# End of the GpSimd stream in the expert block: the steps between the optional overflow blocks and the accumulating loads of the expert rows

A Trainium2 kernel in raw Bass, reviewed for correctness before it was run.

## The reference

~~~python
import jax
import jax.numpy as jnp
from jax import lax
import numpy as np
D_MODEL = 1024
BATCH = 1
SEQ = 512
DEPTH = 1
MEM_LEN = 256
N_ATT_HEADS = 8
ATT_HEAD_DIM = 64
ATT_WIDTH = N_ATT_HEADS * ATT_HEAD_DIM
N_RWKV_HEADS = 8
RWKV_HEAD_DIM = 64
RWKV_WIDTH = N_RWKV_HEADS * RWKV_HEAD_DIM
MIX_WIDTH = ATT_WIDTH + RWKV_WIDTH
MOBA_BLOCK = 256
MOBA_TOP_BLOCKS = 3
MOBA_Q_CHUNK = 16
DECAY_LORA = 64
ICLR_LORA = 64
VRES_LORA = 32
GATE_LORA = 128
RWKV_GN_EPS = 64e-5
N_MEM_HEADS = 4
MEM_HEAD_DIM = D_MODEL // N_MEM_HEADS
N_EXPERTS = 32
N_EXPERT_GROUPS = 8
EXPERTS_PER_GROUP = N_EXPERTS // N_EXPERT_GROUPS
TOP_K = 2
D_EXPERT = 512
MOE_ROW_BLOCK = 128
LN_EPS = 1e-5
RMS_EPS = 1e-6
NEG_INF = -1e30
DEEPNORM_ALPHA = (2 * DEPTH) ** 0.25
DEEPNORM_BETA = (8 * DEPTH) ** -0.25
SHIFT_COLS = 3 * RWKV_WIDTH + DECAY_LORA + ICLR_LORA + GATE_LORA
IN_COLS = 3 * ATT_WIDTH + SHIFT_COLS
RWKV_SPLITS = (RWKV_WIDTH, 2 * RWKV_WIDTH, 3 * RWKV_WIDTH, 3 * RWKV_WIDTH + DECAY_LORA, 3 * RWKV_WIDTH + DECAY_LORA + ICLR_LORA)
kernel_name = 'hybrid_moba_rwkv7_moe_deepnorm'
def layer_norm(x, g, b):
    xf = x.astype(jnp.float32)
    mu = jnp.mean(xf, -1, keepdims=True)
    var = jnp.mean(jnp.square(xf - mu), -1, keepdims=True)
    return ((xf - mu) * lax.rsqrt(var + LN_EPS) * g + b).astype(x.dtype)
def alibi_slopes(n_heads):
    return 2.0 ** (-8.0 * jnp.arange(1, n_heads + 1, dtype=jnp.float32) / n_heads)
def token_shift(z):
    return jnp.pad(z, ((0, 0), (1, 0), (0, 0)))[:, :-1]
def moba_attention(q, k, v):
    B, S, H, hd = q.shape
    nb = -(-S // MOBA_BLOCK)
    s_pad = nb * MOBA_BLOCK
    ksel = max(1, min(MOBA_TOP_BLOCKS, nb - 1))
    pad = ((0, 0), (0, 0), (0, s_pad - S), (0, 0))
    qh = jnp.pad(q.transpose(0, 2, 1, 3), pad) * hd ** -0.5
    kh = jnp.pad(k.transpose(0, 2, 1, 3), pad)
    vh = jnp.pad(v.transpose(0, 2, 1, 3), pad)
    kb = kh.reshape(B, H, nb, MOBA_BLOCK, hd)
    vb = vh.reshape(B, H, nb, MOBA_BLOCK, hd)
    kmean = jnp.mean(kb, axis=3)
    slopes = alibi_slopes(H)[None, :, None, None]
    bi = jnp.arange(B)[:, None, None, None]
    hi = jnp.arange(H)[None, :, None, None]
    blk_ids = jnp.arange(nb)
    offs = jnp.arange(MOBA_BLOCK)
    n_sel = ksel * MOBA_BLOCK
    def chunk(start):
        cur = start // MOBA_BLOCK
        pos_q = start + jnp.arange(MOBA_Q_CHUNK)
        qc = lax.dynamic_slice(qh, (0, 0, start, 0), (B, H, MOBA_Q_CHUNK, hd))
        gate = jnp.einsum('bhqd,bhnd->bhqn', qc, kmean)
        gate = jnp.where(blk_ids < cur, gate, NEG_INF)
        _, idx = lax.top_k(gate, ksel)
        valid = jnp.arange(ksel) < cur
        k_sel = kb[bi, hi, idx]
        v_sel = vb[bi, hi, idx]
        s_sel = jnp.einsum('bhqd,bhqnld->bhqnl', qc, k_sel)
        dist_sel = pos_q[:, None, None] - (idx[..., None] * MOBA_BLOCK + offs)
        s_sel = jnp.where(valid[:, None], s_sel - slopes[..., None] * dist_sel, NEG_INF)
        k_own = lax.dynamic_slice(kh, (0, 0, cur * MOBA_BLOCK, 0), (B, H, MOBA_BLOCK, hd))
        v_own = lax.dynamic_slice(vh, (0, 0, cur * MOBA_BLOCK, 0), (B, H, MOBA_BLOCK, hd))
        dist_own = pos_q[:, None] - (cur * MOBA_BLOCK + offs)[None, :]
        s_own = jnp.einsum('bhqd,bhld->bhql', qc, k_own)
        s_own = jnp.where(dist_own >= 0, s_own - slopes * dist_own, NEG_INF)
        logits = jnp.concatenate([s_sel.reshape(B, H, MOBA_Q_CHUNK, n_sel), s_own], axis=-1)
        p = jax.nn.softmax(logits, axis=-1)
        p_sel = p[..., :n_sel].reshape(B, H, MOBA_Q_CHUNK, ksel, MOBA_BLOCK)
        p_own = p[..., n_sel:]
        return (jnp.einsum('bhqnl,bhqnld->bhqd', p_sel, v_sel)
                + jnp.einsum('bhql,bhld->bhqd', p_own, v_own))
    starts = jnp.arange(0, s_pad, MOBA_Q_CHUNK)
    out = lax.map(chunk, starts)
    out = out.transpose(1, 2, 0, 3, 4).reshape(B, H, s_pad, hd)[:, :, :S]
    return out.transpose(0, 2, 1, 3)
def rwkv7_recurrence(r, w, k, v, a, b):
    B, S, H, hd = r.shape
    def step(state, inp):
        r_t, w_t, k_t, v_t, a_t, b_t = inp
        sa = jnp.einsum('bhij,bhj->bhi', state, a_t)
        state = (state * w_t[:, :, None, :] + sa[..., None] * b_t[:, :, None, :]
                 + v_t[..., None] * k_t[:, :, None, :])
        return state, jnp.einsum('bhij,bhj->bhi', state, r_t)
    xs = tuple(t.transpose(1, 0, 2, 3) for t in (r, w, k, v, a, b))
    _, y = lax.scan(step, jnp.zeros((B, H, hd, hd), jnp.float32), xs)
    return y.transpose(1, 0, 2, 3)
def rwkv7_time_mix(r, k, v, zw, za, zg, w0, w_decay_up, a0, w_iclr_up, w_gate_up,
                   k_k, k_a, r_k, lnx_g, lnx_b):
    B, S, _ = r.shape
    H, hd = N_RWKV_HEADS, RWKV_HEAD_DIM
    log_w = -jax.nn.softplus(-(w0 + jnp.tanh(zw) @ w_decay_up)) - 0.5
    decay = jnp.exp(-jnp.exp(log_w))
    a = jax.nn.sigmoid(a0 + za @ w_iclr_up)
    g = jax.nn.sigmoid(zg) @ w_gate_up
    heads = lambda t: t.reshape(B, S, H, hd)
    kk = heads(k * k_k)
    kk = kk * lax.rsqrt(jnp.maximum(jnp.sum(kk * kk, -1, keepdims=True), 1e-24))
    k = heads(k * (1.0 + (a - 1.0) * k_a))
    r, v, a = heads(r), heads(v), heads(a)
    y = rwkv7_recurrence(r, heads(decay), k, v, -kk, kk * a)
    mu = jnp.mean(y, -1, keepdims=True)
    var = jnp.mean(jnp.square(y - mu), -1, keepdims=True)
    y = ((y - mu) * lax.rsqrt(var + RWKV_GN_EPS)).reshape(B, S, RWKV_WIDTH) * lnx_g + lnx_b
    bonus = (jnp.sum(r * k * r_k, -1, keepdims=True) * v).reshape(B, S, RWKV_WIDTH)
    return (y + bonus) * g
def memory_cross_attention(x, mem, w_q, w_kv, w_o):
    B, S, D = x.shape
    q = (x @ w_q).reshape(B, S, N_MEM_HEADS, MEM_HEAD_DIM).astype(jnp.float32)
    kv = (mem @ w_kv).reshape(B, mem.shape[1], 2, N_MEM_HEADS, MEM_HEAD_DIM).astype(jnp.float32)
    s = jnp.einsum('bshd,bmhd->bhsm', q, kv[:, :, 0]) * MEM_HEAD_DIM ** -0.5
    p = jax.nn.softmax(s, axis=-1)
    o = jnp.einsum('bhsm,bmhd->bshd', p, kv[:, :, 1]).reshape(B, S, D).astype(x.dtype)
    return o @ w_o
def route(xf, w_router, b_router):
    s = jax.nn.sigmoid((xf @ w_router).astype(jnp.float32))
    sel = s + b_router.astype(jnp.float32)
    grp = jnp.sum(lax.top_k(sel.reshape(-1, N_EXPERT_GROUPS, EXPERTS_PER_GROUP), 2)[0], -1)
    g_best = jnp.argmax(grp, axis=-1)
    in_grp = (jnp.arange(N_EXPERTS) // EXPERTS_PER_GROUP)[None, :] == g_best[:, None]
    _, e_idx = lax.top_k(jnp.where(in_grp, sel, NEG_INF), TOP_K)
    w = jnp.take_along_axis(s, e_idx, axis=-1)
    return e_idx, w / jnp.sum(w, -1, keepdims=True)
def moe_ffn(xf, e_idx, gate, w_gate, w_up, w_down):
    N, D = xf.shape
    A = N * TOP_K
    eid = e_idx.reshape(-1)
    tok = jnp.repeat(jnp.arange(N), TOP_K)
    gt = gate.reshape(-1)
    order = jnp.argsort(eid)
    eid_s, tok_s, gt_s = eid[order], tok[order], gt[order]
    counts = jnp.bincount(eid, length=N_EXPERTS)
    off = jnp.cumsum(counts) - counts
    pcounts = (counts + MOE_ROW_BLOCK - 1) // MOE_ROW_BLOCK * MOE_ROW_BLOCK
    pend = jnp.cumsum(pcounts)
    poff = pend - pcounts
    dest = poff[eid_s] + (jnp.arange(A) - off[eid_s])
    M = A + N_EXPERTS * MOE_ROW_BLOCK
    n_blk = M // MOE_ROW_BLOCK
    row_tok = jnp.full((M,), N, jnp.int32).at[dest].set(tok_s.astype(jnp.int32))
    row_gate = jnp.zeros((M,), xf.dtype).at[dest].set(gt_s)
    blk_expert = jnp.minimum(jnp.searchsorted(pend, jnp.arange(n_blk) * MOE_ROW_BLOCK, side='right'), N_EXPERTS - 1)
    x_rows = jnp.concatenate([xf, jnp.zeros((1, D), xf.dtype)], 0)[row_tok]
    x_rows = x_rows.reshape(n_blk, MOE_ROW_BLOCK, D)
    def expert_block(args):
        xb, e = args
        h = jax.nn.silu(xb @ w_gate[e]) * (xb @ w_up[e])
        return h @ w_down[e]
    y = lax.map(expert_block, (x_rows, blk_expert)).reshape(M, D)
    return jax.ops.segment_sum(y * row_gate[:, None], row_tok, num_segments=N + 1)[:N]
def setup_inputs(seed: int = 0) -> dict:
    key = jax.random.key(seed)
    ks = iter(jax.random.split(key, 40))
    f32 = jnp.float32
    def nrm(shape, scale):
        return jax.random.normal(next(ks), shape, f32) * scale
    def unif(shape, lo, hi):
        return jax.random.uniform(next(ks), shape, f32, lo, hi)
    beta = DEEPNORM_BETA
    rv = 3 * ATT_WIDTH + 2 * RWKV_WIDTH
    col_scale = (jnp.ones((IN_COLS,), f32).at[2 * ATT_WIDTH:3 * ATT_WIDTH].set(beta)
                 .at[rv:rv + RWKV_WIDTH].set(beta))
    kv_scale = jnp.concatenate([jnp.ones((D_MODEL,), f32), jnp.full((D_MODEL,), beta, f32)])
    dm1 = max(DEPTH - 1, 0)
    return {
        'x': nrm((BATCH, SEQ, D_MODEL), 1.0),
        'mem': nrm((BATCH, MEM_LEN, D_MODEL), 1.0),
        'w_in': nrm((DEPTH, D_MODEL, IN_COLS), D_MODEL ** -0.5) * col_scale,
        'w_in_vres': nrm((dm1, D_MODEL, VRES_LORA), D_MODEL ** -0.5),
        'mu_shift': unif((DEPTH, SHIFT_COLS), 0.0, 1.0),
        'mu_vres': unif((dm1, VRES_LORA), 0.0, 1.0),
        'w0': unif((DEPTH, RWKV_WIDTH), -3.0, 0.0),
        'w_decay_up': nrm((DEPTH, DECAY_LORA, RWKV_WIDTH), 0.5 * DECAY_LORA ** -0.5),
        'a0': nrm((DEPTH, RWKV_WIDTH), 0.1),
        'w_iclr_up': nrm((DEPTH, ICLR_LORA, RWKV_WIDTH), ICLR_LORA ** -0.5),
        'v0': nrm((dm1, RWKV_WIDTH), 0.1),
        'w_vres_up': nrm((dm1, VRES_LORA, RWKV_WIDTH), VRES_LORA ** -0.5),
        'w_gate_up': nrm((DEPTH, GATE_LORA, RWKV_WIDTH), GATE_LORA ** -0.5),
        'k_k': 0.85 + nrm((DEPTH, RWKV_WIDTH), 0.05),
        'k_a': 1.0 + nrm((DEPTH, RWKV_WIDTH), 0.05),
        'r_k': nrm((DEPTH, N_RWKV_HEADS, RWKV_HEAD_DIM), 0.1),
        'lnx_g': 1.0 + nrm((DEPTH, RWKV_WIDTH), 0.05),
        'lnx_b': nrm((DEPTH, RWKV_WIDTH), 0.02),
        'attn_out_g': 1.0 + nrm((DEPTH, ATT_WIDTH), 0.05),
        'w_out': nrm((DEPTH, MIX_WIDTH, D_MODEL), beta * MIX_WIDTH ** -0.5),
        'w_mem_q': nrm((DEPTH, D_MODEL, D_MODEL), D_MODEL ** -0.5),
        'w_mem_kv': nrm((DEPTH, D_MODEL, 2 * D_MODEL), D_MODEL ** -0.5) * kv_scale,
        'w_mem_o': nrm((DEPTH, D_MODEL, D_MODEL), beta * D_MODEL ** -0.5),
        'w_router': nrm((D_MODEL, N_EXPERTS), D_MODEL ** -0.5),
        'b_router': nrm((N_EXPERTS,), 0.01),
        'w_exp_gate': nrm((DEPTH, N_EXPERTS, D_MODEL, D_EXPERT), D_MODEL ** -0.5),
        'w_exp_up': nrm((DEPTH, N_EXPERTS, D_MODEL, D_EXPERT), D_MODEL ** -0.5),
        'w_exp_down': nrm((DEPTH, N_EXPERTS, D_EXPERT, D_MODEL), beta * D_EXPERT ** -0.5),
        'ln_g': 1.0 + nrm((DEPTH, 3, D_MODEL), 0.05),
        'ln_b': nrm((DEPTH, 3, D_MODEL), 0.02),
    }
def reference(x, mem, w_in, w_in_vres, mu_shift, mu_vres, w0, w_decay_up, a0, w_iclr_up,
              v0, w_vres_up, w_gate_up, k_k, k_a, r_k, lnx_g, lnx_b, attn_out_g, w_out,
              w_mem_q, w_mem_kv, w_mem_o, w_router, b_router, w_exp_gate, w_exp_up,
              w_exp_down, ln_g, ln_b):
    B, S, D = x.shape
    f32 = jnp.float32
    v_first = None
    for l in range(DEPTH):
        w_comb = w_in[l] if l == 0 else jnp.concatenate([w_in[l], w_in_vres[l - 1]], axis=1)
        z = x @ w_comb
        att = z[..., :3 * ATT_WIDTH].astype(f32).reshape(B, S, 3, N_ATT_HEADS, ATT_HEAD_DIM)
        o_att = moba_attention(att[:, :, 0], att[:, :, 1], att[:, :, 2])
        o_att = (o_att * lax.rsqrt(jnp.mean(o_att * o_att, -1, keepdims=True) + RMS_EPS)
                 * attn_out_g[l].reshape(N_ATT_HEADS, ATT_HEAD_DIM)).reshape(B, S, ATT_WIDTH)
        zs = z[..., 3 * ATT_WIDTH:3 * ATT_WIDTH + SHIFT_COLS].astype(f32)
        zs = zs + (token_shift(zs) - zs) * mu_shift[l]
        r, kr, vr, zw, za, zg = jnp.split(zs, RWKV_SPLITS, axis=-1)
        if l == 0:
            v_first = vr
        else:
            zv = z[..., 3 * ATT_WIDTH + SHIFT_COLS:].astype(f32)
            zv = zv + (token_shift(zv) - zv) * mu_vres[l - 1]
            vr = vr + (v_first - vr) * jax.nn.sigmoid(v0[l - 1] + zv @ w_vres_up[l - 1])
        o_rwkv = rwkv7_time_mix(r, kr, vr, zw, za, zg, w0[l], w_decay_up[l], a0[l], w_iclr_up[l],
                                w_gate_up[l], k_k[l], k_a[l], r_k[l], lnx_g[l], lnx_b[l])
        mix = jnp.concatenate([o_att, o_rwkv], axis=-1).astype(x.dtype)
        x = layer_norm(DEEPNORM_ALPHA * x + mix @ w_out[l], ln_g[l, 0], ln_b[l, 0])
        x = layer_norm(DEEPNORM_ALPHA * x + memory_cross_attention(x, mem, w_mem_q[l], w_mem_kv[l], w_mem_o[l]),
                       ln_g[l, 1], ln_b[l, 1])
        xf = x.reshape(B * S, D)
        e_idx, gate = route(xf, w_router, b_router)
        y = moe_ffn(xf, e_idx, gate.astype(x.dtype), w_exp_gate[l], w_exp_up[l], w_exp_down[l])
        x = layer_norm(DEEPNORM_ALPHA * x + y.reshape(B, S, D), ln_g[l, 2], ln_b[l, 2])
    return x
_drawn_inputs = setup_inputs
def setup_inputs(seed=0):
    import zlib
    import numpy as np
    out = dict(_drawn_inputs(seed))
    spreads = {}
    factors = {'lnx_b': 3.293, 'a0': 3.931, 'k_k': 2.723, 'lnx_g': 2.779}
    for name, (base, spread) in spreads.items():
        noise = np.random.default_rng([zlib.crc32(name.encode()), seed]).standard_normal(out[name].shape)
        drawn = base * np.exp(spread * noise) if base else spread * noise
        out[name] = jnp.asarray(drawn.astype(out[name].dtype))
    for name, factor in factors.items():
        out[name] = (out[name] * factor).astype(out[name].dtype)
    return out
~~~

## The kernel before

This version passed the check below.

Parts that the change does not touch are left out, as marked.

~~~python
from contextlib import ExitStack
import concourse.bass as bass
from concourse import mybir
ALU = mybir.AluOpType
ACT = mybir.ActivationFunctionType
F32 = mybir.dt.float32
I32 = mybir.dt.int32
U32 = mybir.dt.uint32
AX_X = mybir.AxisListType.X
P = 128
S = 512
D = 1024
KT = D // P
NT = S // P
MEM = 256
MT = MEM // P
H = 8
HD = 64
W = H * HD
NJ = W // P
CH = 64
NC = S // CH
MH = 4
MHD = D // MH
NE = 32
NGRP = 8
EPG = NE // NGRP
DE = 512
FT = DE // P
CAP = 64
TOP_K = 2
OFF = 1 << 12
NEG = -1e30
LN_EPS = 1e-5
RMS_EPS = 1e-6
GN_EPS = 64e-5
ALPHA = 2.0 ** 0.25
DECAY = 0.6065306597126334
ATT0 = 3 * W
SLOT = KT * 512
ROWS = {}
# ... lines 42 to 46 left out
NROWS = _n
def hybrid_decoder_trunk(nc, x, x_t, mem_t, params, w_in, w_decay_up, w_iclr_up, w_gate_up, w_out, w_mem_q, w_mem_kv, w_mem_o, w_router,
                         b_router, w_exp_gate, w_exp_up, w_exp_down, ln_g, ln_b, out):
    ctx = ExitStack()
    with ctx:
        def sb(name, shape, dt=F32):
            return ctx.enter_context(nc.sbuf_tensor(name, shape, dt))
        def sem(name):
            return ctx.enter_context(nc.semaphore(name))
        part_sems = []
        def part_sem(name):
            part_sems.append(nc.alloc_semaphore(name=name))
# ... lines 59 to 67 left out
        tpair = ctx.enter_context(nc.psum_tensor("tpair", [P, 2, 512], F32))
        cpair = ctx.enter_context(nc.psum_tensor("cpair", [P, 2, 512], F32))
        bank = ([tpair[:, i, :] for i in range(2)] + [cpair[:, i, :] for i in range(2)]
                + [ctx.enter_context(nc.psum_tensor(f"bank{i}", [P, 512], F32)) for i in range(4, 8)])
# ... lines 72 to 116 left out
        GL, GK, GR, GV, GAV, GAQ, GAK, GKV, GO, GQ, GMO = 0, 1, 2, 3, 4, 5, 6, 7, 11, 13, 15
# ... lines 118 to 163 left out
        A = ExitStack()
        with A:
            def sa(name, shape, dt=F32):
                return A.enter_context(nc.sbuf_tensor(name, shape, dt))
# ... lines 168 to 177 left out
            with A1:
                def s1(name, shape, dt=F32):
                    return A1.enter_context(nc.sbuf_tensor(name, shape, dt))
# ... lines 181 to 200 left out
                AV_EARLY = 2
# ... lines 202 to 412 left out
            with A2:
                def s2(name, shape, dt=F32):
                    return A2.enter_context(nc.sbuf_tensor(name, shape, dt))
# ... lines 416 to 456 left out
                RPI = 8
                ROUNDS = NC * RPI
                MS = 30
                UNITS = [(q, j) for q in range(NT) for j in range(NJ)]
# ... lines 461 to 530 left out
                with nc.Block() as block:
# ... lines 532 to 979 left out
                    def _(dve):
                        V = nc.vector
# ... lines 982 to 1201 left out
        HALF = SLOT // 2
# ... lines 1203 to 1220 left out
        B = ExitStack()
        with B:
            def sB(name, shape, dt=F32):
                return B.enter_context(nc.sbuf_tensor(name, shape, dt))
# ... lines 1225 to 1397 left out
            xs_rows = nc.dram_tensor("xs_rows", (S, D), F32, kind="Internal").ap()
# ... lines 1399 to 1406 left out
            with nc.Block() as block:
# ... lines 1408 to 1518 left out
                def _(dve):
# ... lines 1520 to 1527 left out
                    dve.wait_ge(t2_full, 2 * NT)
                    nc.vector.tensor_copy(x2T[:, 4:8, (NT - 1) * P:S],
                                          bank[2 * NT - 1][:, :].rearrange("p (k s) -> p k s", k=4))\
                        .then_inc(t2_dve, 1)
                    dve.wait_ge(lg_full, 1)
                    nc.vector.tensor_copy(lg[:, :], bank[0][0:NE, :]).then_inc(lg_read, 1)
                    dve.wait_ge(aff_done, 1)
                    dve.wait_ge(route_consts, 1)
                    V = nc.vector
                    link(dve, V.tensor_tensor(sel[:, :, :], aff[:, :, :], brb[:, :].unsqueeze(1)
                                              .to_broadcast([P, NT, NE]), ALU.add))
                    s4 = sel[:, :, :].rearrange("p t (g i) -> p (t g) i", i=EPG)
                    pr6 = pair[:, :, :, :].rearrange("p t g i -> p (t g) i")
                    V.tensor_tensor(pr6[:, :, 0:3], s4[:, :, 0:3], s4[:, :, 1:4], ALU.add)
                    V.tensor_tensor(pr6[:, :, 3:5], s4[:, :, 0:2], s4[:, :, 2:4], ALU.add)
                    link(dve, V.tensor_tensor(pr6[:, :, 5:6], s4[:, :, 0:1], s4[:, :, 3:4], ALU.add))
                    grp, geq, gsel = (g8[:, i, :, :] for i in range(3))
                    link(dve, V.tensor_reduce(grp, pair[:, :, :, :], AX_X, ALU.max))
                    def first_largest(values, n, tmp_, onehot, wts, m):
                        shape = [P, NT, n]
                        link(dve, V.tensor_reduce(m, values, AX_X, ALU.max))
                        link(dve, V.tensor_tensor(tmp_, values, m.unsqueeze(2).to_broadcast(shape), ALU.is_equal))
                        link(dve, V.tensor_tensor(tmp_, tmp_, wts.unsqueeze(1).to_broadcast(shape), ALU.mult))
                        link(dve, V.tensor_reduce(m, tmp_, AX_X, ALU.max))
                        link(dve, V.tensor_tensor(onehot, tmp_, m.unsqueeze(2).to_broadcast(shape), ALU.is_equal))
                    first_largest(grp, NGRP, geq, gsel, from_last[:, NE - NGRP:NE], t1c[:, 0, :])
                    out_, masked, tmp_ = (sc3[:, i, :, :] for i in range(3))
                    gb = gsel.rearrange("p t g -> p (t g)").unsqueeze(2).to_broadcast([P, NT * NGRP, EPG])
                    as4 = lambda v: v.rearrange("p t (g i) -> p (t g) i", i=EPG)
                    link(dve, V.tensor_scalar(as4(out_), gb, 1.0, -NEG, ALU.subtract, ALU.mult))
                    link(dve, V.tensor_tensor(as4(masked), as4(sel[:, :, :]), gb, ALU.mult))
                    link(dve, V.tensor_tensor(masked, masked, out_, ALU.add))
                    first_largest(masked, NE, tmp_, oh[:, 0, :, :], from_last[:, :], t1c[:, 1, :])
                    link(dve, V.scalar_tensor_tensor(masked, oh[:, 0, :, :], 3 * NEG, masked, ALU.mult, ALU.add))
                    first_largest(masked, NE, tmp_, oh[:, 1, :, :], from_last[:, :], t1c[:, 2, :])
                    V.tensor_tensor(oh[:, 2, :, :], oh[:, 0, :, :], oh[:, 1, :, :], ALU.add).then_inc(oh_done, 1)
                    for k in range(TOP_K):
                        link(dve, V.tensor_tensor(tmp_, oh[:, k, :, :], aff[:, :, :], ALU.mult))
                        link(dve, V.tensor_reduce(wsel[:, k, :], tmp_, AX_X, ALU.add))
                    link(dve, V.tensor_tensor(wsel[:, 2, :], wsel[:, 0, :], wsel[:, 1, :], ALU.add))
                    link(dve, V.reciprocal(wsel[:, 2, :], wsel[:, 2, :]))
                    link(dve, V.tensor_tensor(wsel[:, 0:TOP_K, :], wsel[:, 0:TOP_K, :], wsel[:, 2, :].unsqueeze(1)
                                              .to_broadcast([P, TOP_K, NT]), ALU.mult))
                    wide = [P, TOP_K, NT, NE]
                    V.tensor_tensor(sel_rows[:, :, :, 2, :], oh[:, 0:TOP_K, :, :],
                                    wsel[:, 0:TOP_K, :].unsqueeze(3).to_broadcast(wide), ALU.mult)
                    dve.wait_ge(rk_full, 1)
                    cum = bank[2][:, 0:P].rearrange("p (t e) -> p t e", t=NT)
                    tot = bank[2][:, P:2 * P].rearrange("p (t e) -> p t e", t=NT)
                    offs = sc3[:, 0, :, :]
                    link(dve, V.memset(offs[:, 0, :], 0.0))
                    for t in range(1, NT):
                        link(dve, V.tensor_tensor(offs[:, t, :], tot[:, t - 1, :], offs[:, t - 1, :], ALU.add))
                    link(dve, V.tensor_tensor(rank[:, :, :], cum, offs, ALU.add))
                    link(dve, V.tensor_tensor(ohr[:, :, :, :], oh[:, 0:TOP_K, :, :], rank[:, :, :].unsqueeze(1)
                                              .to_broadcast(wide), ALU.mult))
                    link(dve, V.tensor_reduce(place[:, :], ohr[:, :, :, :].rearrange("p k t e -> p (k t) e"), AX_X,
                                              ALU.add))
                    slots_of(dve, 1)
                    link(dve, V.tensor_tensor(counts[:, :], tot[:, NT - 1, :], offs[:, NT - 1, :], ALU.add))
                    link(dve, V.tensor_reduce(most_f[:, :], counts[:, :], AX_X, ALU.max))
                    link(dve, V.tensor_scalar(blk_f[:, :], thresholds[:, :], most_f[:, 0:1], None, ALU.is_lt))
                    link(dve, V.tensor_reduce(most_f[:, :], blk_f[:, :], AX_X, ALU.add))
                    link(dve, V.tensor_copy(more_i[:, :], most_f[:, :]))
                    table_read(dve, 1)
        LAST = NE - 1
        halfp = sb("halfp", [P, 2])
        tokc = sb("tokc", [P, 1], I32)
        rowc = sb("rowc", [P, 1], I32)
        gatec = sb("gatec", [P, 1])
        xg = sb("xg", [CAP, 3, D])
        xgT = sb("xgT", [P, KT, CAP])
        sil = sb("sil", [CAP, DE])
        hb = sb("hb", [CAP, DE])
        hT = sb("hT", [P, FT, CAP])
        ye = sb("ye", [P, 3, DE])
        comb = sb("comb", [P, NT, 2 * CAP])
        combT = sb("combT", [P, S])
        total = sb("total", [P, NT, 3])
        nmean = sb("nmean", [P, NT])
        eps = sb("eps", [P, 1])
        y_rows = nc.dram_tensor("y_rows", (TOP_K * S * 2, D // 2), F32, kind="Internal").ap()
        n3 = Norm(2)
        xg_zero, ye_zero, zero_out = sem("xg_zero"), sem("ye_zero"), sem("zero_out")
        xg_here = [sem(f"xg_here{s}") for s in range(3)]
        y_out = [sem(f"y_out{s}") for s in range(3)]
        xgt_full, xgt_read, w_read = sem("xgt_full"), sem("xgt_read"), sem("w_read")
        sil_done, h_done = sem("sil_done"), sem("h_done")
        ht_full, ht_read, y_scaled = sem("ht_full"), sem("ht_read"), sem("y_scaled")
        comb_done, comb_full, comb_read = sem("comb_done"), sem("comb_full"), sem("comb_read")
        y_read, acc_full = [sem(f"y_read{i}") for i in range(NT)], sem("acc_full")
        mean_done, square_done, x_scaled = sem("mean_done"), sem("square_done"), sem("x_scaled")
        out_done = sem("out_done")
        f_end, f_cols, f_x, f_out = sem("f_end"), sem("f_cols"), sem("f_x"), sem("f_out")
        f_w = [sem(f"f_w{i}") for i in range(3)]
        f_t, f_xt, f_gu, f_sil, f_h = sem("f_t"), sem("f_xt"), sem("f_gu"), sem("f_sil"), sem("f_h")
        f_ht, f_hr, f_y, f_ys = sem("f_ht"), sem("f_hr"), sem("f_y"), sem("f_ys")
        both = (0, 1)
        y_v = y_rows.rearrange("(k t h) c -> t k (h c)", k=TOP_K, h=2)
        ob = expert_slot(0, 0)[:, 0:NT * D].rearrange("p (t d) -> p t d", t=NT)
        spare = expert_slot(0, 1)[:, 0:2 * D].rearrange("p (b d) -> p b d", b=2)
        acc = ((6, 7), (0, 1), (3, 2), (4, 5))
        def gu_read(eng, e):
            eng.wait_ge(w_read, 4 * e + 2)
        def down_read(eng, e):
            eng.wait_ge(w_read, 4 * e + 4)
        def rows_out(eng):
            for s in range(3):
                eng.wait_ge(y_out[s], 16 * len(range(s, LAST, 3)))
            eng.wait_ge(zero_out, 16)
        def further_blocks(eng, before, body):
            n = eng.value_load(more_i[0:1, 0:1], min_val=0, max_val=S // CAP - 1)
            with eng.If(n > 0):
                before()
                with eng.Fori(1, n + 1) as blk:
                    body(blk)
            return n
        def turn_of(blk, e):
            return blk * NE + e - (NE - 1)
        with nc.Block() as block:
            @block.sync
            def _(sp):
                order = ((0, 0), (1, 0), (0, 1), (1, 1), (2, 0), (2, 1))
                used = (1, 1, 2, 2, 3, 4)
                stream = [(e, j) for e in range(NE) for j in range(6)]
                n3.load(sp)
                for n, (e, j) in enumerate(stream):
                    if e < 3:
                        continue
                    sp.wait_ge(w_read, 4 * (e - 3) + used[j])
                    e_, j_ = stream[n - 4]
                    half_here(sp, e_, *order[j_])
                    load_half(sp, e, *order[j])
                def before():
                    down_read(sp, LAST - 1)
                def body(blk):
                    with sp.Fori(0, NE) as e:
                        sp.wait_ge(f_end, turn_of(blk, e))
                        for i in range(3):
                            sp.dma_start(expert_slot(0, i), expert_w[i][e]).then_inc(f_w[i], 16)
                further_blocks(sp, before, body)
                for t in range(NT):
                    sp.wait_ge(n3.shifted, t + 1)
                    sp.dma_start(out[0, t * P:(t + 1) * P, :], ob[:, t, :]).then_inc(out_done, 16)
                sp.wait_ge(out_done, 16 * NT)
            @block.gpsimd
            def _(pool):
                limit = pool.alloc_register(name="limit")
                limits = pool.alloc_register(name="limits")
                pool.reg_mov(limits, 0)
                zero_i, one_f = halfp[:, 0:1].bitcast(I32), halfp[:, 1:2]
                def below(rows):
                    pool.reg_add(limit, limits, rows - 1)
                    return limit
                def gather(dst, idx):
                    return pool.indirect_dma_start(dst, None, xs_rows[:, :],
                                                   bass.IndirectOffsetOnAxis(idx.bitcast(U32), 0),
                                                   bounds_check=below(S), oob_is_err=False)
                def scatter(idx, src):
                    return pool.indirect_dma_start(y_rows[:, :], bass.IndirectOffsetOnAxis(idx.bitcast(U32), 0),
                                                   src, None, bounds_check=below(TOP_K * S * 2), oob_is_err=False)
                def rows_in(e):
                    if e >= 3:
                        pool.wait_ge(xgt_full, e - 2)
                    gather(xg[:, e % 3, :], tabs[0:CAP, e, 0:1]).then_inc(xg_here[e % 3], 16)
                for s in range(3):
                    pool.memset(xg[:, s, :], 0.0).then_inc(xg_zero, 1)
                    pool.wait_ge(xg_zero, s + 1)
                    rows_in(s)
                pool.memset(ye[:, 2, :], 0.0).then_inc(ye_zero, 1)
                pool.wait_ge(ye_zero, 1)
                scatter(tabs[:, LAST, 1:2], ye[:, 2, :]).then_inc(zero_out, 16)
                pool.memset(eps[:, :], LN_EPS).then_inc(ye_zero, 1)
                pool.memset(halfp[:, 0:1], 0.0).then_inc(f_end, 1)
                pool.memset(halfp[:, 1:2], 1.0).then_inc(ye_zero, 1)
                for e in range(LAST):
                    if e + 3 < NE:
                        rows_in(e + 3)
                    pool.wait_ge(y_scaled, e + 1)
                    scatter(tabs[:, e, 1:2], ye[:, e % 3, :]).then_inc(y_out[e % 3], 16)
                def before():
                    pool.wait_ge(xgt_full, LAST)
                    pool.wait_ge(ye_zero, 3)
                    rows_out(pool)
                def body(blk):
                    with pool.Fori(0, NE) as e:
                        g = turn_of(blk, e)
                        pool.wait_ge(f_end, g)
                        pool.wait_ge(tabs_done, blk + 1)
                        pool.tensor_tensor(tokc[:, :], tabs[:, e, 0:1], zero_i, ALU.add).then_inc(f_cols, 1)
                        pool.tensor_tensor(rowc[:, :], tabs[:, e, 1:2], zero_i, ALU.add).then_inc(f_cols, 1)
                        pool.tensor_tensor(gatec[:, :], tabs[:, e, 2:3].bitcast(F32), one_f, ALU.mult)\
                            .then_inc(f_cols, 1)
                        pool.wait_ge(f_cols, g * 3)
                        gather(xg[:, 0, :], tokc[0:CAP, :]).then_inc(f_x, 16)
                        pool.wait_ge(f_ys, g)
                        scatter(rowc[:, :], ye[:, 0, :]).then_inc(f_out, 16)
                        pool.wait_ge(f_out, g * 16)
                        pool.tensor_tensor(gatec[:, :], one_f, one_f, ALU.mult).then_inc(f_end, 1)
                more = further_blocks(pool, before, body)
                rows_out(pool)
                pool.wait_ge(x_scaled, 1)
                pool.wait_ge(f_end, more * NE + 1)
                for k in range(TOP_K):
                    for t in range(NT):
                        if k:
                            pool.wait_ge(y_read[t], 16 * k)
                        pool.dma_start(x1[:, t, :], y_v[t * P:(t + 1) * P, k, :], accum_op=ALU.add)\
                            .then_inc(y_read[t], 16)
            @block.tensor
            def _(pe):
                def turn(dst, src, first):
                    if first:
                        return nc.tensor.matmul(dst, src, ident[0:CAP, 0:CAP], start=True, stop=True)
                    return nc.tensor.transpose(dst, src, ident[0:CAP, 0:CAP])
                def turned_tokens(s):
                    for k in range(KT):
                        last = turn(bank[0][:, k * CAP:(k + 1) * CAP], xg[:, s, k:D:KT], k == 0)
                    return last
                def turned_hidden():
                    for k in range(FT):
                        last = turn(bank[4][:, k * CAP:(k + 1) * CAP], hb[:, k:DE:FT], k == 0)
                    return last
                def gate_up_terms(s, ks):
                    for k in ks:
                        for m in both:
                            last = nc.tensor.matmul(bank[1 + s][m * CAP:(m + 1) * CAP, :], xgT[:, k, :],
                                                    expert_slot(s, m)[:, k * DE:(k + 1) * DE],
                                                    start=(k == 0), stop=(k == KT - 1))
                    return last
                def down_terms(s, ks):
                    for k in ks:
                        for m in both:
                            o = k * D + m * 512
                            last = nc.tensor.matmul(bank[5][m * CAP:(m + 1) * CAP, :], hT[:, k, :],
                                                    expert_slot(s, 2)[:, o:o + 512],
                                                    start=(k == 0), stop=(k == FT - 1))
                    return last
                def tokens(e):
                    pe.wait_ge(xg_here[e % 3], 16 * (e // 3 + 1))
                    turned_tokens(e % 3).then_inc(xgt_full, 1)
                def gate_up(e):
                    pe.wait_ge(xgt_read, e + 1)
                    for h in range(2):
                        half_here(pe, e, 0, h)
                        half_here(pe, e, 1, h)
                        gate_up_terms(e % 3, range(h * KT // 2, (h + 1) * KT // 2)).then_inc(w_read, 1)
                def down(e):
                    pe.wait_ge(h_done, e + 1)
                    turned_hidden().then_inc(ht_full, 1)
                    pe.wait_ge(ht_read, e + 1)
                    if e:
                        pe.wait_ge(y_scaled, e)
                    for h in range(2):
                        half_here(pe, e, 2, h)
                        down_terms(e % 3, range(h * FT // 2, (h + 1) * FT // 2)).then_inc(w_read, 1)
                tokens(0)
                for e in range(LAST):
                    gate_up(e)
                    if e + 1 < LAST:
                        tokens(e + 1)
                    down(e)
                    if e == 0:
                        pe.wait_ge(comb_done, 1)
                        for t in range(NT):
                            last = nc.tensor.transpose(bank[7][:, t * P:(t + 1) * P], comb[:, t, :], ident[:, :])
                        last.then_inc(comb_full, 1)
                def before():
                    pe.wait_ge(y_scaled, LAST)
                def body(blk):
                    pe.wait_ge(hits_done, blk + 1)
                    table_product(pe)
                    with pe.Fori(0, NE) as e:
                        g = turn_of(blk, e)
                        pe.wait_ge(f_x, g * 16)
                        turned_tokens(0).then_inc(f_t, 1)
                        pe.wait_ge(f_xt, g)
                        pe.wait_ge(f_w[0], g * 16)
                        pe.wait_ge(f_w[1], g * 16)
                        gate_up_terms(0, range(KT)).then_inc(f_gu, 1)
                        pe.wait_ge(f_h, g)
                        turned_hidden().then_inc(f_ht, 1)
                        pe.wait_ge(f_hr, g)
                        pe.wait_ge(f_w[2], g * 16)
                        down_terms(0, range(FT)).then_inc(f_y, 1)
                further_blocks(pe, before, body)
                tokens(LAST)
                gate_up(LAST)
                down(LAST)
                def combined(t):
                    for hf in range(2):
                        c = slice(hf * CAP, (hf + 1) * CAP)
                        last = nc.tensor.matmul(bank[acc[t][hf]][:, :], combT[c, t * P:(t + 1) * P],
                                                ye[c, LAST % 3, :], start=True, stop=True)
                    last.then_inc(acc_full, 1)
                pe.wait_ge(comb_read, 1)
                pe.wait_ge(y_scaled, NE)
                for t in range(NT):
                    combined(t)
            @block.scalar
            def _(act):
                def tokens(e):
                    act.wait_ge(xgt_full, e + 1)
                    nc.scalar.activation(xgT[:, :, :].rearrange("p k c -> p (k c)"), bank[0][:, :], ACT.Copy)\
                        .then_inc(xgt_read, 1)
                def silu(e):
                    gu_read(act, e)
                    nc.scalar.activation(sil[:, :], bank[1 + e % 3][0:CAP, :], ACT.Silu).then_inc(sil_done, 1)
                def scaled(e):
                    if e == 2:
                        act.wait_ge(zero_out, 16)
                    if e >= 3:
                        act.wait_ge(y_out[e % 3], 16 * (e // 3))
                    down_read(act, e)
                    nc.scalar.activation(ye[:, e % 3, :], bank[5][:, :], ACT.Copy,
                                         scale=tabs[:, e, 2:3].bitcast(F32)).then_inc(y_scaled, 1)
                tokens(0)
                for e in range(LAST):
                    silu(e)
                    if e + 1 < LAST:
                        tokens(e + 1)
                    scaled(e)
                    if e == 0:
                        act.wait_ge(comb_full, 1)
                        nc.scalar.activation(combT[:, :], bank[7][:, :], ACT.Copy).then_inc(comb_read, 1)
                def before():
                    rows_out(act)
                def body(blk):
                    with act.Fori(0, NE) as e:
                        g = turn_of(blk, e)
                        act.wait_ge(f_t, g)
                        nc.scalar.activation(xgT[:, :, :].rearrange("p k c -> p (k c)"), bank[0][:, :], ACT.Copy)\
                            .then_inc(f_xt, 1)
                        act.wait_ge(f_gu, g)
                        nc.scalar.activation(sil[:, :], bank[1][0:CAP, :], ACT.Silu).then_inc(f_sil, 1)
                        act.wait_ge(f_y, g)
                        act.wait_ge(f_cols, g * 3)
                        nc.scalar.activation(ye[:, 0, :], bank[5][:, :], ACT.Copy, scale=gatec[:, :])\
                            .then_inc(f_ys, 1)
                further_blocks(act, before, body)
                tokens(LAST)
                silu(LAST)
                act.wait_ge(ye_zero, 2)
                nc.scalar.activation(nmean[:, 0:1], eps[:, :], ACT.Sqrt)
                act.wait_ge(y_out[LAST % 3], 16 * (LAST // 3))
                down_read(act, LAST)
                nc.scalar.activation(ye[:, LAST % 3, :], bank[5][:, :], ACT.Copy).then_inc(y_scaled, 1)
                for t in range(NT):
                    act.wait_ge(mean_done, t + 1)
                    nc.scalar.activation(spare[:, t % 2, :], x1[:, t, :], ACT.Square, bias=nmean[:, t:t + 1],
                                         accum_out=total[:, t, 2:3]).then_inc(square_done, 1)
                    act.wait_ge(square_done, t + 1)
                    nc.scalar.activation(rstd[:, t:t + 1], total[:, t, 2:3], ACT.Sqrt, bias=eps[:, :], scale=1.0 / D)\
                        .then_inc(n3.rooted, 1)
            @block.vector
            def _(dve):
                V = nc.vector
                def hidden(e):
                    dve.wait_ge(sil_done, e + 1)
                    V.tensor_tensor(hb[:, :], bank[1 + e % 3][CAP:P, :], sil[:, :], ALU.mult).then_inc(h_done, 1)
                def turned(e):
                    dve.wait_ge(ht_full, e + 1)
                    V.tensor_copy(hT[:, :, :].rearrange("p k c -> p (k c)"), bank[4][:, 0:FT * CAP])\
                        .then_inc(ht_read, 1)
                for t in range(NT):
                    link(dve, V.tensor_scalar(comb[:, t, :], hit[:, t, :], sel_rows[:, 0, t, 2, LAST:NE], None, ALU.mult))
                    ins = V.scalar_tensor_tensor(comb[:, t, :], hit[:, NT + t, :], sel_rows[:, 1, t, 2, LAST:NE],
                                                 comb[:, t, :], ALU.mult, ALU.add)
                ins.then_inc(comb_done, 1)
                for e in range(LAST):
                    hidden(e)
                    turned(e)
                    if e == 1:
                        V.tensor_scalar(x1[:, :, :], x1[:, :, :], ALPHA, None, ALU.mult).then_inc(x_scaled, 1)
                def before():
                    rows_out(dve)
                    dve.wait_ge(xg_here[LAST % 3], 16 * (LAST // 3 + 1))
                    dve.wait_ge(y_scaled, LAST)
                def body(blk):
                    dve.wait_ge(f_end, turn_of(blk, 0))
                    V.tensor_scalar(place[:, :], place[:, :], -float(CAP), None, ALU.add).then_inc(place_down, 1)
                    dve.wait_ge(place_down, blk)
                    slots_of(dve, blk + 1)
                    table_read(dve, blk + 1)
                    with dve.Fori(0, NE) as e:
                        g = turn_of(blk, e)
                        dve.wait_ge(f_sil, g)
                        V.tensor_tensor(hb[:, :], bank[1][CAP:P, :], sil[:, :], ALU.mult).then_inc(f_h, 1)
                        dve.wait_ge(f_ht, g)
                        V.tensor_copy(hT[:, :, :].rearrange("p k c -> p (k c)"), bank[4][:, 0:FT * CAP])\
                            .then_inc(f_hr, 1)
                further_blocks(dve, before, body)
                hidden(LAST)
                turned(LAST)
                def summed(t):
                    dve.wait_ge(y_read[t], 16 * TOP_K)
                    dve.wait_ge(acc_full, t + 1)
                    for hf in range(2):
                        v = x1[:, t, hf * 512:(hf + 1) * 512]
                        V.scalar_tensor_tensor(v, v, 1.0, bank[acc[t][hf]][:, :], ALU.mult, ALU.add,
                                               accum_out=total[:, t, hf:hf + 1]).then_inc(n3.added, 1)
                    dve.wait_ge(n3.added, 2 * t + 2)
                    V.tensor_scalar(nmean[:, t:t + 1], total[:, t, 0:1], total[:, t, 1:2], -1.0 / D, ALU.add, ALU.mult)\
# ... lines 1931 to 1950 left out
_INS = ["x", "x_t", "mem_t", "params", "w_in", "w_decay_up", "w_iclr_up", "w_gate_up", "w_out", "w_mem_q", "w_mem_kv",
        "w_mem_o", "w_router", "b_router", "w_exp_gate", "w_exp_up", "w_exp_down", "ln_g", "ln_b"]
def kernel(**inputs):
# ... lines 1954 to 1963 left out
    for name in _INS:
        a = np.ascontiguousarray(laid[name])
        arrays[f"in_{name}"] = a
        args.append(nc.dram_tensor(f"in_{name}", a.shape, mybir.dt.from_np(a.dtype), kind="ExternalInput").ap())
    out = nc.dram_tensor("out_0", (1, S, D), F32, kind="ExternalOutput").ap()
# ... lines 1969 to 1972 left out
~~~

## The change

After the optional further blocks, the GpSimd stream now first waits until every overflow turn has ended. It then sets `gatec` back to one and counts that write on `f_cols`. Only after that does it wait for the scattered rows and for the scaled residual and start the accumulating loads into `x1`. The `f_end` wait moves up so that the `gatec` write follows the last overflow turn, and the result of the kernel is meant to stay the same.

~~~diff
--- before.py
+++ after.py
@@ -1724,11 +1724,12 @@
                         scatter(rowc[:, :], ye[:, 0, :]).then_inc(f_out, 16)
                         pool.wait_ge(f_out, g * 16)
                         pool.tensor_tensor(gatec[:, :], one_f, one_f, ALU.mult).then_inc(f_end, 1)
                 more = further_blocks(pool, before, body)
+                pool.wait_ge(f_end, more * NE + 1)
+                pool.tensor_tensor(gatec[:, :], one_f, one_f, ALU.mult).then_inc(f_cols, 1)
                 rows_out(pool)
                 pool.wait_ge(x_scaled, 1)
-                pool.wait_ge(f_end, more * NE + 1)
                 for k in range(TOP_K):
                     for t in range(NT):
                         if k:
                             pool.wait_ge(y_read[t], 16 * k)
~~~

## The check

The check is the build for the chip, then a run in the instruction-level simulator with its race detector on. The run must end, and the outputs must be finite and agree with the reference within bounds. The ways it can end:

A. it passes
B. a data race: two accesses to the same memory (SBUF, PSUM or DRAM) that nothing orders, a PSUM bank conflict among them
C. a semaphore race: a wait that different increments can meet, or an increment or clear that is not ordered with a wait and can change what the wait sees
D. deadlock or hang: instructions wait on each other for ever, whether the build finds the cycle, the simulator stops, or the run times out
E. NaN or inf turns up in an output or on the way
F. wrong values: finite, but they differ from the reference by more than the check allows
G. a read of memory that was never written or still holds another tile's data, or an access out of bounds
H. the build refuses the kernel: no space, an operand or instruction that the hardware rules do not allow, or a check of the builder such as low-precision accumulation
I. the chip stops the program with an error

## The review, before the run

The change adds one Pool instruction, `pool.tensor_tensor(gatec[:, :], one_f, one_f, ALU.mult).then_inc(f_cols, 1)`, and moves `pool.wait_ge(f_end, more * NE + 1)` ahead of it. Both lie outside the `If` of `further_blocks`, so they run whether `more` is 0 or larger.

**Input `one_f` (least trusted).** `one_f` is `halfp[:, 1:2]`. Its only writer is `pool.memset(halfp[:, 1:2], 1.0).then_inc(ye_zero, 1)`, the third increment of `ye_zero`, after the `ye` and `eps` memsets. The only Pool wait on `ye_zero` that covers it is `pool.wait_ge(ye_zero, 3)`, and that line is in `before()`, which runs only under `eng.If(n > 0)`.

With `more` = 0, the relevant Pool order is:
- memset `halfp[:, 0:1]`, which takes `f_end` to 1;
- memset `halfp[:, 1:2]`, which takes `ye_zero` to 3;
- gathers and scatters with `y_scaled` waits;
- `value_load` and a branch not taken;
- `wait_ge(f_end, 0 * 32 + 1)`;
- the new read of `one_f`.

The `f_end` wait is met by the memset of column 0, which precedes the memset of column 1, so it says nothing about column 1. The Pool's earlier `wait_ge(ye_zero, 1)` covers only `ye`. The `y_scaled` waits come from ACT through gathers that no wait ties to this memset. ACT's `wait_ge(ye_zero, 2)` is too low, and the Pool waits on nothing after it before the new read.

What remains is program order on one engine. Off TensorE, the rest of this code does not rely on that for a read after a write: DVE pairs go through `link` or a direct wait on a semaphore such as `mean_done`, ACT waits on its own `square_done`, and the body reads `one_f` only after `ye_zero` reaches 3. The Trainium skill's page "GPSIMD Engine Reference" says consecutive Pool instructions are no barrier between cores. Here each core reads only partitions it wrote, so silicon would likely return 1.0. A happens-before detector still has no edge for the pair.

**Which path runs.** There are 512 tokens times 2 choices over 32 experts, a mean of 32 rows against `CAP` = 64. `more` is therefore probably 0, the unguarded path. With `more` > 0, `before()` supplies the missing wait.

**Output `gatec`.** The last earlier write is the body's final `tensor_tensor`, which raises `f_end`. The total is 1 + `more` * 32, exactly the new wait. ACT reads `gatec` as `scale`, then raises `f_ys`, which the Pool awaits before that final write. With `more` = 0 nothing else in this block touches `gatec`. Safe.

**Semaphore `f_cols`.** The body adds 3 per turn, and ACT and Pool wait for `g * 3`. The extra increment comes after all `f_end` increments, hence after `f_ys` of the last turn and after ACT's last `f_cols` wait. No wait can be met early. Nobody waits for the added count, which is harmless.

**Hang.** The Pool itself raises `f_end`, and all its increments precede the moved wait in both paths. `rows_out`, `x_scaled` and `y_read` keep their counts. No cycle arises.

**Accumulating loads.** They still follow `rows_out`, `x_scaled` and `f_end`, and the second choice waits for `y_read[t]` at 16. Unchanged.

**Build and operands.** The same `[P, 1]` fp32 `tensor_tensor` on the same tiles already stands in the body. No PSUM operand, no new buffer, no new register beyond the existing expression. Safe.

**Values.** `gatec` is not read afterwards, so the outputs cannot change. The memset executes long before the read in simulated time, so neither NaN nor an unwritten read is expected.

The open question is whether the detector counts two Pool accesses without a semaphore as unordered. The guards throughout the code suggest that it does.

Chances: A 0.29, B 0.64, C 0.02, D 0.01, E 0.01, F 0.01, G 0.01, H 0.01, I 0.00.

Forecast: B

## The result

The version failed with a data race.

~~~text
RaceCondition: Single-core race (core 0)
READ(halfp) without proper synchronization with prior op WRITE(halfp) which is Pool instruction #72, but this READ is only synchronized with Pool instructions through #71.
Prior Instruction I-5825 :  PL Memset out=[dt.float32@halfp_set+1:[[2, 128], [1, 1]]] mode=Const constant=1065353216  update:S[ye_zero]++1
Current Instruction I-6089 :  PL TensorTensor wait:S[f_end]>=R[Pool_tmp_6086] out=[dt.float32@gatec_set:[[1, 128], [1, 1]]] in=[dt.float32@halfp_set+1:[[2, 128], [1, 1]], dt.float32@halfp_set+1:[[2, 128], [1, 1]]] op=AluOpType.mult  update:S[f_cols]++1
~~~

## The repair

A later version passed the same check. Against the failing version:

~~~diff
--- before.py
+++ after.py
@@ -1719,18 +1719,19 @@
                         pool.tensor_tensor(gatec[:, :], tabs[:, e, 2:3].bitcast(F32), one_f, ALU.mult)\
                             .then_inc(f_cols, 1)
                         pool.wait_ge(f_cols, g * 3)
                         gather(xg[:, 0, :], tokc[0:CAP, :]).then_inc(f_x, 16)
                         pool.wait_ge(f_ys, g)
                         scatter(rowc[:, :], ye[:, 0, :]).then_inc(f_out, 16)
                         pool.wait_ge(f_out, g * 16)
                         pool.tensor_tensor(gatec[:, :], one_f, one_f, ALU.mult).then_inc(f_end, 1)
                 more = further_blocks(pool, before, body)
+                pool.wait_ge(ye_zero, 3)
                 pool.wait_ge(f_end, more * NE + 1)
                 pool.tensor_tensor(gatec[:, :], one_f, one_f, ALU.mult).then_inc(f_cols, 1)
                 rows_out(pool)
                 pool.wait_ge(x_scaled, 1)
                 for k in range(TOP_K):
                     for t in range(NT):
                         if k:
                             pool.wait_ge(y_read[t], 16 * k)
                         pool.dma_start(x1[:, t, :], y_v[t * P:(t + 1) * P, k, :], accum_op=ALU.add)\
~~~

## Why

**The cause.** The change adds a read of `one_f` on a path where nothing waits for the write of `one_f`. The new line is `pool.tensor_tensor(gatec[:, :], one_f, one_f, ALU.mult).then_inc(f_cols, 1)`, and `one_f` is `halfp[:, 1:2]`. Its only writer is `pool.memset(halfp[:, 1:2], 1.0).then_inc(ye_zero, 1)`, also on Pool.

**How the message arises.** Pool issues two memsets in a row. The first fills `halfp[:, 0:1]` and raises `f_end`. The second fills `halfp[:, 1:2]` and raises `ye_zero`. The tool calls the second write Pool instruction #72. Nothing stands between the two in the code, so #71 is the memset of column 0, if the numbering is consecutive.

The reading instruction carries the wait on `f_end` for a register value, which is the line `pool.wait_ge(f_end, more * NE + 1)`. With `more` at 0 the value is 0 * 32 + 1 = 1. The memset of column 0 alone meets that. It gives order up to #71 and leaves #72 out, as the message says: "this READ is only synchronized with Pool instructions through #71".

The waits on other engines in between do not help:
- The `y_scaled` counts are raised by ACT and go back to gathers that Pool issues. The first three gathers are issued before #72 and say nothing about it. The later gathers and the scatters behind the `y_scaled` waits are issued after #72, but issuing later does not show that #72 has completed.
- The only earlier Pool wait on `ye_zero` in the printed main path is for 1, which covers `ye` alone.
- The wait for 3 is in `before()`, inside `with eng.If(n > 0):`.

The message therefore points to a run with `more` at 0. With `more` above 0, `before()` would have ordered #72 ahead of the read.

**Why the earlier version passed.** Its only reads of `one_f` were in `body(blk)`, which runs after `before()`. The change put a new read outside that guard.

**The repair.** The added line is `pool.wait_ge(ye_zero, 3)`, directly after `further_blocks`, on both paths. Pool raises `ye_zero` three times in all: for the `ye` memset, the `eps` memset and the `halfp[:, 1:2]` memset. A count of 3 therefore needs all three, #72 among them. This is a real completion edge from write to read, so it cures the fault and does more than silence the check. The repaired version passed the same check.

The repair diff has no other changed line. The `f_end` wait moved earlier and the increment on `f_cols` stand unchanged in the passing version, so neither is the fault. The `f_end` wait is still needed to order the new write of `gatec` after the last overflow turn when `more` is above 0.

**Not settled.** No run shows the path with `more` above 0 for this change. It is also not shown whether the detector would have accepted the same pair had some other semaphore edge covered #72 (not run).

## On a chip

Harm on a chip is unlikely, though no chip run is shown. The Trainium skill's page "GPSIMD Engine Reference" puts the stale read between consecutive Pool instructions that cross cores, and here both instructions cover the same 128 partitions with many Pool instructions between them. In the printed code nothing reads `gatec` after the new write, so even a stale read of `one_f` would not reach an output.

## The review in hindsight

The review forecast B and named the right pair. The deciding step was to ask which wait covers the only writer of `one_f`, and to see that `wait_ge(ye_zero, 3)` stands in `before()`, under `If(n > 0)`. It then put numbers into the wait that remains: with `more` = 0 the `f_end` wait is for 1, met by the memset of column 0, "so it says nothing about column 1". The tool's #71 and #72 agree with this.

One sentence can be misread. In "the Pool waits on nothing after it before the new read", "it" is ACT's `wait_ge(ye_zero, 2)`: Pool awaits nothing that ACT raises after that wait, since ACT then raises `y_scaled` to `NE` and Pool waits for it up to `LAST`. The sentence does not deny the `y_scaled` waits in the list above it.

The review kept A at 0.29 because it was unsure whether the detector counts two Pool accesses in program order as unordered. The run shows that it does.

## What to carry to other kernels

When an operand is read at a new place, find its writer and check that a wait for a count that cannot be reached before that write has completed, or for two accesses of one engine an explicit drain, dominates the new place. Here `wait_ge(ye_zero, 1)` dominated the new read but was too low. A wait inside an `If` body does not cover the code after the `If` when the body is skipped. Evaluate register-valued waits on the path not taken, where a count such as `more * NE + 1` falls to its smallest value and may cover only an earlier write. Program order on one engine did not satisfy the race detector here, even for two Pool instructions.
